# A change to a kernel

A Trainium2 kernel in raw Bass. Each change is traced through the code before it is run; then its result is given, and at the end why.

## The inputs

From the reference program:

~~~python
D_MODEL = 1024
BATCH = 1
SEQ = 256
DEPTH = 2
N_Q_HEADS = 8
N_KV_HEADS = 2
HEAD_DIM = 64
ATT_WIDTH = N_Q_HEADS * HEAD_DIM
KV_WIDTH = N_KV_HEADS * HEAD_DIM
WINDOW = 128
BLOCK = 128
ROT_DIM = HEAD_DIM // 4
ROPE_THETA = 500000.0
CONV_WIDTH = D_MODEL - ATT_WIDTH
CONV_GROUPS = 8
CONV_K = 3
MIX_WIDTH = ATT_WIDTH + CONV_WIDTH
Q_END = ATT_WIDTH
K_END = Q_END + KV_WIDTH
V_END = K_END + KV_WIDTH
B_END = V_END + CONV_WIDTH
C_END = B_END + CONV_WIDTH
IN_WIDTH = C_END + CONV_WIDTH
D_FF_DENSE = 2816
N_EXPERTS = 8
TOP_K = 2
D_FF_EXPERT = 3584
N_DENSE = (DEPTH + 1) // 2
N_MOE = DEPTH // 2
EPS = 1e-5
NEG_INF = -1e30
kernel_name = "hybrid_swa_shortconv_moe_encoder"
_drawn_inputs = setup_inputs
def setup_inputs(seed: int = 0) -> dict:
    key = jax.random.key(seed)
    ks = jax.random.split(key, 20)
    f32 = jnp.float32
    def nrm(k, shape, fan_in):
        return jax.random.normal(k, shape, f32) * (fan_in ** -0.5)
    def gain(k, shape):
        return 1.0 + 0.05 * jax.random.normal(k, shape, f32)
    x = jax.random.normal(ks[0], (BATCH, SEQ, D_MODEL), f32)
    positions = jnp.broadcast_to(jnp.arange(SEQ, dtype=jnp.int32), (BATCH, SEQ))
    return {
        "x": x,
        "positions": positions,
        "mix_norm_g": gain(ks[1], (DEPTH, D_MODEL)),
        "w_in": nrm(ks[2], (DEPTH, D_MODEL, IN_WIDTH), D_MODEL),
        "conv_w": nrm(ks[3], (DEPTH, CONV_K, CONV_WIDTH), CONV_K),
        "sink": 0.5 * jax.random.normal(ks[4], (DEPTH, N_Q_HEADS), f32),
        "att_out_g": gain(ks[5], (DEPTH, ATT_WIDTH)),
        "conv_out_g": gain(ks[6], (DEPTH, CONV_WIDTH)),
        "w_out": nrm(ks[7], (DEPTH, MIX_WIDTH, D_MODEL), MIX_WIDTH),
        "ffn_norm_g": gain(ks[8], (DEPTH, D_MODEL)),
        "dense_w_gate": nrm(ks[9], (N_DENSE, D_MODEL, D_FF_DENSE), D_MODEL),
        "dense_w_up": nrm(ks[10], (N_DENSE, D_MODEL, D_FF_DENSE), D_MODEL),
        "dense_w_down": nrm(ks[11], (N_DENSE, D_FF_DENSE, D_MODEL), D_FF_DENSE),
        "router_w": nrm(ks[12], (N_MOE, D_MODEL, N_EXPERTS), D_MODEL),
        "moe_w_gate": nrm(ks[13], (N_MOE, N_EXPERTS, D_MODEL, D_FF_EXPERT), D_MODEL),
        "moe_w_up": nrm(ks[14], (N_MOE, N_EXPERTS, D_MODEL, D_FF_EXPERT), D_MODEL),
        "moe_w_down": nrm(ks[15], (N_MOE, N_EXPERTS, D_FF_EXPERT, D_MODEL), D_FF_EXPERT),
        "final_norm_g": gain(ks[16], (D_MODEL,)),
    }
def setup_inputs(seed=0):
    import zlib
    import numpy as np
    out = dict(_drawn_inputs(seed))
    spreads = {}
    factors = {'sink': 6.027}
    for name, (base, spread) in spreads.items():
        noise = np.random.default_rng([zlib.crc32(name.encode()), seed]).standard_normal(out[name].shape)
        drawn = base * np.exp(spread * noise) if base else spread * noise
        out[name] = jnp.asarray(drawn.astype(out[name].dtype))
    for name, factor in factors.items():
        out[name] = (out[name] * factor).astype(out[name].dtype)
    return out
~~~

## The kernel

This version passes the check below. Parts that the changes do not touch are left out, as marked.

~~~python
from contextlib import ExitStack
import numpy as np
import concourse.bass as bass
from concourse import mybir
ALU = mybir.AluOpType
ACT = mybir.ActivationFunctionType
AX = mybir.AxisListType.X
F32 = mybir.dt.float32
F32R = mybir.dt.float32r
I32 = mybir.dt.int32
U32 = mybir.dt.uint32
P = 128
D = 1024
KT = D // P
SEQ = 256
NT = SEQ // P
NH, NKV, HD = 8, 2, 64
# ... lines 18 to 23 left out
HR = ROT // 2
# ... lines 25 to 29 left out
NE = 8
# ... lines 31 to 130 left out
GROUPS = {(p, w): sorted((Group(p, w, i) for i in range(group_count(p, w))), key=lambda g: g.wide)
# ... lines 132 to 243 left out
ANY_PARTS = ((slice(0, P), slice(0, P * HALF_TILES[1])), (slice(0, 64), slice(P * HALF_TILES[1], P * HALF_TILES[0])))
# ... lines 245 to 249 left out
def build_trunk(nc, x_d, pos_d, mix_g, w_in, conv_w, sink, att_g, conv_g, w_out, ffn_g, dg, du, dd,
                router, eg, eu, ed, final_g, out_d):
    ctx = ExitStack()
    with ctx:
        def sb(name, shape, dt=F32):
            return ctx.enter_context(nc.sbuf_tensor(name, shape, dt))
        front = ExitStack()
        def front_sb(name, shape, dt=F32):
            return front.enter_context(nc.sbuf_tensor(name, shape, dt))
        def sem(name):
            return ctx.enter_context(nc.semaphore(name))
        bank = [ctx.enter_context(nc.psum_tensor(f"bank{i}", [P, 512], F32)) for i in range(8)]
        x = sb("x", [P, NT, D])
        xn = sb("xn", [P, NT, D])
# ... lines 264 to 267 left out
        before = sb("before", [P, P])
        iota = sb("iota", [P, SEQ])
# ... lines 270 to 277 left out
        eps = sb("eps", [P, 1])
        table_warm = sb("table_warm", [P, 1])
# ... lines 280 to 286 left out
        ss_part = sb("ss_part", [P, NT, 2])
        std = sb("std", [P, NT])
        rstd = sb("rstd", [P, NT])
# ... lines 290 to 300 left out
        rden = sb("rden", [P, NT, NH])
        top = sb("top", [P, NT, 8])
        topi = sb("topi", [P, NT, 8], U32)
        topf = sb("topf", [P, NT, 2])
        gdiff = sb("gdiff", [P, NT])
        gexp = sb("gexp", [P, NT])
        gden = sb("gden", [P, NT])
# ... lines 308 to 313 stand in the diff
        gate_of = sb("gate_of", [P, NT, NE])
        keys = sb("keys", [P, NE])
        at_rank = sb("at_rank", [P, NE, NE])
        picked = sb("picked", [P, 2, NT, NE, NE])
        slot_r = sb("slot_r", [P, NT, NE])
        gate_r = sb("gate_r", [P, NT, NE])
        over = sb("over", [P, NE])
        over_any = sb("over_any", [P, 1])
        order = sb("order", [P, NE], U32)
# ... lines 323 to 341 left out
        eights = front_sb("eights", [P, P], F32R)
# ... lines 343 to 346 left out
        def sb_in(stack, name, shape, dt=F32):
            return stack.enter_context(nc.sbuf_tensor(name, shape, dt))
# ... lines 349 to 367 left out
            at_wide_hi = sb_in(one, "at_wide_hi", [P, 2, 512], F32R)
            at_wide_lo = sb_in(one, "at_wide_lo", [P, 2, 512], F32R)
        at_late = sb("at_late", [P, 2048])
        yt = sb("yt", [P, 2, D])
        gselT = sb("gselT", [P, 2, SEQ])
        sel_buf = sb("sel_buf", [P, NT * SEQ])
        gsel = sb("gsel", [P, 2, NT, P])
        nsink = sb("nsink", [P, 2, NH])
        last_acts = sb("last_acts", [P, KT * plain_slots(NP - 1)])
        def flat(u):
            k = SLOT[u]
            if k < SLOTS_FIRST:
                return ring[:, k, :]
            return ring_after[:, (k - SLOTS_FIRST) * UCOLS:(k - SLOTS_FIRST + 1) * UCOLS]
        def by_rows(u, cols=BN):
            return flat(u).rearrange("p (k n) -> p k n", n=cols)
        def turn_order(cols):
            return cols.rearrange("p (j t) -> p t j", j=32)
# ... lines 386 to 415 left out
        z = xn[:, :, 0:CW]
        bb = xn[:, :, CW:D]
# ... lines 418 to 434 left out
        sumsq_done, ms_done, std_done, rstd_done = (
            sem("sumsq_done"), sem("ms_done"), sem("std_done"), sem("rstd_done"))
# ... lines 437 to 452 left out
        silu_done, gated_done, gT_done, atTh_done, atTl_done = (
            sem("silu_done"), sem("gated_done"), sem("gT_done"), sem("atTh_done"), sem("atTl_done"))
        router_ready, route_turned, route_x_act, route_x_dve = (
            sem("router_ready"), sem("route_turned"), sem("route_x_act"), sem("route_x_dve"))
        slots_done, g_turned, last_half = sem("slots_done"), sem("g_turned"), sem("last_half")
        dense_half = sem("dense_half")
# ... lines 459 to 464 stand in the diff
        ring_in = [sem(f"ring_in{n}") for n in range(SLOTS_AFTER)]
        unit_used = sem("unit_used")
        w_hi_done, w_lo_done, w_used = sem("w_hi_done"), sem("w_lo_done"), sem("w_used")
        sel_done, gsel_done = sem("sel_done"), sem("gsel_done")
        first_gather, first_lo, first_plain = sem("first_gather"), sem("first_lo"), sem("first_plain")
        gathered_hi = sem("gathered_hi")
# ... lines 471 to 475 left out
        last_rows, moe_done = sem("last_rows"), sem("moe_done")
        y_last, final_sumsq = sem("y_last"), sem("final_sumsq")
# ... lines 478 to 497 left out
        def gained(t, c):
            half = slice(512 * c, 512 * c + 512)
            return xn[:, t, half], x[:, t, half], gain_rows[:, half]
# ... lines 501 to 509 left out
        LOGITS = (7, 0)
        KEY, RANKS, GAIN = 6, 1, 5
# ... lines 512 to 523 left out
        def _(sp):
            for t in range(NT):
                sp.dma_start(x[:, t, :], x_d[0, t * P:(t + 1) * P, :]).then_inc(x_in[t], 16)
            def mixer_loads(layer):
# ... lines 528 to 531 left out
                for name, _, buf, _ in MIX_UNITS:
# ... lines 533 to 538 left out
                    if name.startswith("out"):
                        c = int(name[3])
                        cc = slice(c * 512, (c + 1) * 512)
# ... lines 542 to 577 left out
            sp.wait_ge(order_done, 1)
            loaded = {}
            def expert(r):
                if r not in loaded:
                    loaded[r] = sp.value_load(order[0:1, r:r + 1], min_val=0, max_val=NE - 1)
# ... lines 583 to 592 left out
            def gate_up_loads(first, r, b, w_v, blocks):
                cols = FE // blocks
                e, kk = expert(r), UCOLS // cols
                own = slice(cols * b, cols * b + cols)
# ... lines 597 to 624 left out
            for t in range(NT):
                for c in range(2):
                    half = slice(c * 512, (c + 1) * 512)
                    sp.wait_ge(final_done, 2 * t + c + 1)
                    sp.dma_start(out_d[0, t * P:(t + 1) * P, half], xn[:, t, half]).then_inc(stored, 16)
            sp.wait_ge(stored, 64)
        @block.gpsimd
        def _(pool):
            n = 0
            def link(ins):
                nonlocal n
                n += 1
                ins.then_inc(pool_done, 1)
# ... lines 638 to 651 left out
            link(nc.gpsimd.memset(eps[:, :], EPS))
# ... lines 653 to 656 left out
            link(nc.gpsimd.affine_select(out=mask[:, 0, :], in_=mask[:, 0, :], compare_op=ALU.is_ge, fill=NEG,
                                         base=WINDOW, pattern=[[-1, SEQ]], channel_multiplier=1))
            link(nc.gpsimd.affine_select(out=mask[:, 1, :], in_=mask[:, 1, :], compare_op=ALU.is_ge, fill=NEG,
# ... lines 660 to 662 left out
            link(nc.gpsimd.iota(iota[:, :], [[1, SEQ]], base=0, channel_multiplier=0,
                                allow_small_or_imprecise_dtypes=True))
            link(nc.gpsimd.iota(down_from[:, :], [[-1, NE]], base=NE - 1, channel_multiplier=0,
# ... lines 666 to 678 left out
        def _(act):
            def copy(out, in_, **kw):
                return nc.scalar.activation(out, in_, ACT.Copy, **kw)
            def split_hi(n, src, ring, width=PW):
# ... lines 683 to 685 left out
                if len(src.shape) == 3:
                    out = out.rearrange("p (k c) -> p k c", k=src.shape[1])
                elif len(src.shape) == 4:
                    out = out.rearrange("p (k g c) -> p k g c", k=src.shape[1], g=src.shape[2])
# ... lines 690 to 704 left out
            def norm_stats(n, changed):
                halves = [(t, c) for c in range(2) for t in range(NT)] if n in (1, 3) else \
                    [(t, c) for t in range(NT) for c in range(2)]
                for i, (t, c) in enumerate(halves):
# ... lines 709 to 718 left out
                    nc.scalar.activation(prob[:, 1024 * t + 512 * c:1024 * t + 512 * c + 512] if n == 3 else xn[:, t, half], x[:, t, half], ACT.Square,
                                         accum_out=ss_part[:, t, c:c + 1]).then_inc(sumsq_done, 1)
                act.wait_ge(ms_done, n + 1)
                nc.scalar.activation(std[:, :], ss[:, :], ACT.Sqrt).then_inc(std_done, 1)
# ... lines 723 to 743 left out
            def exps(layer, t):
                for n, b in enumerate(SCORE_BANKS):
                    act.wait_ge(masked_done, 4 * (2 * layer + t) + n + 1)
                    for i in range(2):
                        h = 2 * b + i
                        nc.scalar.activation(prob[:, h * 256:(h + 1) * 256], bank[b][:, i * SEQ:(i + 1) * SEQ], ACT.Exp,
                                             bias=nmx[:, t, h:h + 1], scale=HD ** -0.5,
                                             accum_out=psums[:, t, h:h + 1]).then_inc(exp_done, 1)
# ... lines 752 to 760 left out
            def mixer(layer):
# ... lines 762 to 775 left out
                act.wait_ge(rstd_done, 2 * layer + 1)
                for t in range(NT):
                    copy(qkv[:, t, 0:AW].rearrange("p (c g d) -> p g c d", g=NKV, d=HD),
                         bank[4 + t][:, :].rearrange("p (g c d) -> p g c d", g=NKV, d=HD),
                         scale=rstd[:, t:t + 1]).then_inc(qkv_out, 1)
# ... lines 781 to 785 left out
                for t in range(NT):
                    copy(qkv[:, t, AW:QKV], bank[6 + t][:, 0:256], scale=rstd[:, t:t + 1]).then_inc(qkv_out, 1)
                pieces(12, 14)
                used(9)
                for t in range(NT):
                    copy(z[:, t, :], bank[4 + t][:, :], scale=rstd[:, t:t + 1]).then_inc(c_out, 1)
# ... lines 792 to 806 left out
                for t in range(NT):
                    copy(bb[:, t, :], bank[4 + t][:, :], scale=rstd[:, t:t + 1]).then_inc(b_out, 1)
# ... lines 809 to 817 left out
                nc.scalar.activation(sq, yc, ACT.Square).then_inc(sq_done, 1)
# ... lines 819 to 823 left out
                nc.scalar.activation(prob[:, 0:1024], attT, ACT.Square).then_inc(attss_done, 1)
                nc.scalar.activation(table_warm[:, :], eps[:, :], ACT.Sqrt)
                pieces(22, 24)
                act.wait_ge(cms_done, layer + 1)
                nc.scalar.activation(std_a[:, :], bank[CMS][:, NT:2 * NT], ACT.Sqrt, bias=eps[:, 0:1],
                                     scale=1.0 / AW)
                nc.scalar.activation(std_c[:, :], bank[CMS][:, 0:NT], ACT.Sqrt, bias=eps[:, 0:1],
# ... lines 831 to 840 left out
            def dense():
# ... lines 842 to 845 left out
                def silus(h, first, wait_free=True):
# ... lines 847 to 849 left out
                    else:
                        act.wait_ge(rstd_done, 2)
                    for t in range(NT):
                        ins = nc.scalar.activation(silu[:, t, :], bank[gu_bank(h) + t][:, 0:HALF], ACT.Silu,
                                                   scale=rstd[:, t:t + 1])
# ... lines 855 to 972 left out
            def experts_of_any_size():
                for s in range(ANY_NS + 1):
# ... lines 975 to 982 left out
                    if s < ANY_NS:
                        for g in range(GT):
                            act.wait_ge(all_gu_done, GT * s + g + 1)
                            for rows, cols in ANY_PARTS:
                                ins = nc.scalar.activation(g_silu[rows, cols], bank[0][rows, cols], ACT.Silu)
                            ins.then_inc(all_silu_done, 1)
# ... lines 989 to 1004 stand in the diff
                with act.If(over_size < 1):
                    experts_by_size()
                    last_norm()
                with act.Else():
                    experts_of_any_size()
                    last_norm()
# ... lines 1011 to 1015 left out
            copy(table_warm[:, :], ident[:, 0:1])
# ... lines 1017 to 1021 left out
            act.wait_ge(gdiff_done, 1)
            for t in range(NT):
                nc.scalar.activation(gexp[:, t:t + 1], gdiff[:, t:t + 1], ACT.Exp,
                                     scale=rstd[:, t:t + 1]).then_inc(gexp_done, 1)
            experts()
        @block.vector
        def _(dve):
            steps = [0]
            def link(ins):
                steps[0] += 1
                ins.then_inc(dve_step, 1)
                dve.wait_ge(dve_step, steps[0])
            v = nc.vector
            def split_lo(n, src, ring, width=PW):
                dve.wait_ge(hi_done, n + 1)
                out, h = lo[:, ring, 0:width], hi[:, ring, 0:width]
                if len(src.shape) == 3:
                    out, h = (a.rearrange("p (k c) -> p k c", k=src.shape[1]) for a in (out, h))
                elif len(src.shape) == 4:
                    out, h = (a.rearrange("p (k g c) -> p k g c", k=src.shape[1], g=src.shape[2]) for a in (out, h))
                v.tensor_tensor(out, src, h, ALU.subtract).then_inc(lo_done, 1)
# ... lines 1043 to 1052 left out
            def norm_scale(n):
                dve.wait_ge(sumsq_done, 4 * (n + 1))
                link(v.tensor_tensor(ss[:, :], ss_part[:, :, 0], ss_part[:, :, 1], ALU.add))
                v.tensor_scalar(ss[:, :], ss[:, :], 1.0 / D, EPS, ALU.mult, ALU.add).then_inc(ms_done, 1)
                dve.wait_ge(std_done, n + 1)
                v.reciprocal(rstd[:, :], std[:, :]).then_inc(rstd_done, 1)
                dve.wait_ge(rstd_done, n + 1)
            def norm_lo(n, gain, banks):
                if n > 0:
                    dve.wait_ge(xThi_first, 2 * n)
                    for k in range(2):
                        v.scalar_tensor_tensor(out=act_lo[:, k, 0:P], in0=bank[FIRST_TURN[n]][:, k * P:k * P + P],
                                               scalar=gain[:, k:k + 1], in1=act_hi[:, k, 0:P],
                                               op0=ALU.mult, op1=ALU.subtract).then_inc(xTlo_first, 1)
                for k in range(KT):
                    dve.wait_ge(xThi_done, KT * n + 2 * (k // 2) + 2)
                    if n > 0 and k < 2:
                        v.scalar_tensor_tensor(out=act_lo[:, k, P:SEQ], in0=bank[banks[0]][:, k * SEQ + P:k * SEQ + SEQ],
                                               scalar=gain[:, k:k + 1], in1=act_hi[:, k, P:SEQ],
                                               op0=ALU.mult, op1=ALU.subtract).then_inc(xTlo_done, 1)
                        continue
                    v.scalar_tensor_tensor(out=act_lo[:, k, :], in0=bank[banks[k // 2]][:, (k % 2) * 256:(k % 2) * 256 + 256],
                                           scalar=gain[:, k:k + 1], in1=act_hi[:, k, :],
                                           op0=ALU.mult, op1=ALU.subtract).then_inc(xTlo_done, 1)
                    if n == 0 and k == 1:
                        mix_pieces(0, 0, 1)
            def rope_angles():
# ... lines 1080 to 1085 left out
                shape = [P, NT, HR]
                link(v.tensor_tensor(ang[:, :, :], pos_f[:, :].unsqueeze(2).to_broadcast(shape),
                                     inv_freq[:, :].unsqueeze(1).to_broadcast(shape), ALU.mult))
# ... lines 1089 to 1093 left out
                for f, quarter in ((0, 0.25), (1, 0.0)):
                    w = turns[:, f]
                    link(v.tensor_scalar(w, ang[:, :, :], 1.0 / two_pi, quarter, ALU.mult, ALU.add))
                    link(v.tensor_scalar(w, w, big, None, ALU.add))
                    link(v.tensor_scalar(w, w, big, None, ALU.subtract))
                    r = cs[:, f]
                    link(v.scalar_tensor_tensor(out=r, in0=w, scalar=-c1, in1=ang[:, :, :], op0=ALU.mult, op1=ALU.add))
                    link(v.scalar_tensor_tensor(out=r, in0=w, scalar=-c2, in1=r, op0=ALU.mult, op1=ALU.add))
                    link(v.scalar_tensor_tensor(out=r, in0=w, scalar=-c3, in1=r, op0=ALU.mult, op1=ALU.add))
                    if f == 0:
                        link(v.tensor_scalar(r, r, float(np.pi / 2), None, ALU.add))
                    ins = v.tensor_scalar(w, r, 3.1415925, -3.1415925, ALU.min, ALU.max)
                ins.then_inc(trig_arg, 1)
            def rope(layer):
# ... lines 1108 to 1115 left out
                shape = [P, NT, NH + NKV, HR]
                for t in range(NT):
                    cos = cs[:, 0, t].unsqueeze(1).to_broadcast([P, NH + NKV, HR])
                    sin = cs[:, 1, t].unsqueeze(1).to_broadcast([P, NH + NKV, HR])
# ... lines 1120 to 1122 left out
                v.tensor_tensor(x1, rope_t[:, 0], rope_t[:, 1], ALU.subtract)
                v.tensor_tensor(x2, rope_t[:, 2], rope_t[:, 3], ALU.add).then_inc(rope_done, 1)
            def masked_scores(layer, t):
                i = 2 * layer + t
                edge = slice(P, SEQ) if t == 0 else slice(0, P)
                for n, b in enumerate(SCORE_BANKS):
                    dve.wait_ge(scores_done, 4 * i + n + 1)
                    two = slice(2 * b, 2 * b + 2)
                    two_heads = bank[b][:, :].rearrange("p (h n) -> p h n", h=2)
                    link(v.tensor_tensor(two_heads[:, :, edge], two_heads[:, :, edge],
                                         mask[:, t, edge].unsqueeze(1).to_broadcast([P, 2, P]), ALU.add))
# ... lines 1134 to 1137 left out
                v.tensor_tensor(sinkd[:, t, :], sink_sb[:, layer, :], nmx[:, t, :], ALU.add).then_inc(sinkd_done, 1)
            def denominators(layer, t):
                dve.wait_ge(exp_done, (NH + 1) * (2 * layer + t + 1))
                link(v.tensor_tensor(den[:, t, :], psums[:, t, :], esink[:, t, :], ALU.add))
                v.reciprocal(rden[:, t, :], den[:, t, :]).then_inc(rden_done, 1)
# ... lines 1143 to 1151 left out
            def mixer(layer):
# ... lines 1153 to 1178 left out
                for t in range(NT):
                    v.scalar_tensor_tensor(out=z[:, t, :], in0=bank[6 + t][:, :], scalar=rstd[:, t:t + 1],
# ... lines 1181 to 1188 left out
                for w in (1, 2):
                    for k in range(CT):
                        ins = v.scalar_tensor_tensor(out=yc[:, k, :], in0=zT[:, k, w:w + SEQ],
                                                     scalar=cw[:, layer, w, k:k + 1], in1=yc[:, k, :],
                                                     op0=ALU.mult, op1=ALU.add)
# ... lines 1194 to 1196 left out
                for b in range(2):
                    c = slice(2 * b, 2 * b + 2)
                    v.tensor_tensor(yc[:, c, :], yc[:, c, :], bank[4 + b][:, :].rearrange("p (c n) -> p c n", c=2),
                                    ALU.mult).then_inc(yc_done, 1)
                for k in range(CT):
                    dve.wait_ge(mixhi_done, 4 * layer + k + 1)
                    v.scalar_tensor_tensor(out=act_lo[:, 4 + k, :], in0=yc[:, k, :], scalar=g_conv[:, layer, k:k + 1],
                                           in1=act_hi[:, 4 + k, :], op0=ALU.mult, op1=ALU.subtract).then_inc(mixlo_done, 1)
                divided(layer, 0)
                divided(layer, 1)
                for k in range(4):
                    dve.wait_ge(atthi_done, 4 * layer + k + 1)
                    v.scalar_tensor_tensor(out=act_lo[:, k, :], in0=attT[:, k, :], scalar=g_att[:, layer, k:k + 1],
                                           in1=act_hi[:, k, :], op0=ALU.mult, op1=ALU.subtract).then_inc(attlo_done, 1)
                dve.wait_ge(sq_done, layer + 1)
                v.tensor_reduce(sq_sum, sq.rearrange("p k n -> p n k"), AX, ALU.add).then_inc(sq_summed, 1)
                dve.wait_ge(attss_done, layer + 1)
                v.tensor_reduce(asq_sum, prob[:, 0:1024].rearrange("p (k n) -> p n k", k=4), AX,
                                ALU.add).then_inc(asq_summed, 1)
                pieces(22, 24)
                dve.wait_ge(cstd_done, layer + 1)
                v.reciprocal(rstd_a[:, :], std_a[:, :])
                v.reciprocal(rstd_c[:, :], std_c[:, :]).then_inc(rstds_done, 1)
                pieces(24, 26)
                def add_out(c, t, part, scale):
                    xs = x[:, t, c * 512:(c + 1) * 512]
                    return v.scalar_tensor_tensor(out=xs, in0=bank[OUT_BANKS[c][part] + t][:, :], scalar=scale[:, t:t + 1],
                                                  in1=xs, op0=ALU.mult, op1=ALU.add)
# ... lines 1225 to 1260 left out
            def router_parts():
                v.tensor_scalar(eights[:, :], ones[:, :], float(NE), None, ALU.mult)
                v.tensor_scalar(down_part[:, :], down_from[:, :], 1.0 / (NE * P), None, ALU.mult)
                v.tensor_reduce(fold[:, :], ident[:, :].rearrange("p (g e) -> p e g", g=4)[:, 0:NE, :], AX, ALU.add)
                dve.wait_ge(router_in, 16)
                dve.wait_ge(g_turned, 1)
                v.tensor_tensor(rout[:, :, 0:NE], rout[:, :, 0:NE],
                                bank[GAIN][:, 0:KT].unsqueeze(2).to_broadcast([P, KT, NE]),
# ... lines 1269 to 1277 left out
            def dense():
                b0 = DENSE_BASE
                def gate(h, half):
                    dve.wait_ge(silu_done, h + 1)
                    for t in range(NT):
                        ins = v.scalar_tensor_tensor(out=gated[:, 2 * half + t, :], in0=bank[gu_bank(h) + t][:, HALF:BLK],
                                                     scalar=rstd[:, t:t + 1], in1=silu[:, t, :],
                                                     op0=ALU.mult, op1=ALU.mult)
                    ins.then_inc(gated_done, 1)
                def turned(h, half):
                    dve.wait_ge(atTh_done, h + 1)
                    v.tensor_tensor(at_lo[half][:, :], bank[TURN_BANKS[half]][:, :], at_hi[half][:, :],
                                    ALU.subtract).then_inc(atTl_done, 1)
# ... lines 1291 to 1319 left out
                for t in range(NT):
# ... lines 1321 to 1324 left out
                    for c in range(2):
                        xs = x[:, t, c * 512:(c + 1) * 512]
                        v.tensor_tensor(xs, xs, bank[3 + 2 * t + c][:, :], ALU.add).then_inc(x_changed, 1)
            def route():
                for t in range(NT):
                    dve.wait_ge(logT_done, t + 1)
                    v.tensor_copy(logT[:, t, :], bank[LOGIT_T[t]][:, 0:P]).then_inc(logT_out, 1)
                dve.wait_ge(sumsq_done, 16)
                link(v.tensor_tensor(ss[:, :], ss_part[:, :, 0], ss_part[:, :, 1], ALU.add))
                v.tensor_scalar(ss[:, :], ss[:, :], 1.0 / D, EPS, ALU.mult, ALU.add).then_inc(ms_done, 1)
                logits = [bank[LOGITS[t]][:, 0:NE] for t in range(NT)]
                for t in range(NT):
                    dve.wait_ge(logits_done, t + 1)
# ... lines 1338 to 1361 stand in the diff
                ranks = bank[RANKS][:, 0:NT * NE].rearrange("p (t e) -> p t e", t=NT)
                link(v.scalar_tensor_tensor(out=rank1[:, :, :], in0=ranks, scalar=1.0, in1=chosen[:, :, :].bitcast(F32),
                                            op0=ALU.add, op1=ALU.mult))
                link(v.tensor_scalar(slots[:, :, :], rank1[:, :, :], 1.0, None, ALU.subtract))
                for t in range(NT):
                    ins = v.tensor_tensor(picked[:, 0, t], at_rank[:, :, :],
                                          slots[:, t, :].unsqueeze(1).to_broadcast([P, NE, NE]), ALU.mult)
                link(ins)
                link(v.tensor_reduce(slot_r[:, :, :], picked[:, 0], AX, ALU.add))
                dve.wait_ge(rstd_done, 4)
                build_sel(0)
                dve.wait_ge(gexp_done, 2)
                link(v.tensor_scalar(gden[:, :], gexp[:, :], 1.0, None, ALU.add))
                link(v.reciprocal(gates[:, :, 0], gden[:, :]))
                link(v.tensor_tensor(gates[:, :, 1], gates[:, :, 0], gexp[:, :], ALU.mult))
                for c in range(2):
                    for t in range(NT):
                        ins = v.tensor_scalar(gsum[:, c, t, :], oneh[:, c, t, :], gates[:, t, c:c + 1], None, ALU.mult)
                link(ins)
                link(v.tensor_tensor(gate_of[:, :, :], gsum[:, 0], gsum[:, 1], ALU.add))
                for t in range(NT):
                    ins = v.tensor_tensor(picked[:, 1, t], at_rank[:, :, :],
                                          gate_of[:, t, :].unsqueeze(1).to_broadcast([P, NE, NE]), ALU.mult)
                link(ins)
                link(v.tensor_reduce(gate_r[:, :, :], picked[:, 1], AX, ALU.add))
            def build_sel(p):
                a = 0
                for r in PAIRS[p]:
                    for t in range(NT):
                        ins = v.tensor_scalar(sel[:, t, a:a + CAPS[r]], iota[:, 0:CAPS[r]], slot_r[:, t, r:r + 1],
                                              rstd[:, t:t + 1], ALU.is_equal, ALU.mult)
                    a += CAPS[r]
                ins.then_inc(sel_done, 1)
            def experts_by_size():
                def build_gsel(p):
                    for w in range(2):
                        r = PAIRS[p][w]
                        for g in GROUPS[p, w]:
                            for t in range(NT):
                                ins = v.tensor_scalar(gsel[:, g.tile, t, g.row:g.row + g.n],
                                                      iota[:, g.first_slot:g.first_slot + g.n], slot_r[:, t, r:r + 1],
                                                      gate_r[:, t, r:r + 1], ALU.is_equal, ALU.mult)
                    ins.then_inc(gsel_done, 1)
                def add_rows(q, b):
                    t, c = q // 2, q % 2
                    xs = x[:, t, c * 512:(c + 1) * 512]
                    return v.tensor_tensor(xs, xs, bank[b][:, :], ALU.add)
                def extra(p, n):
# ... lines 1410 to 1420 left out
                    else:
                        m = pair_slots(q)
                        k = slice(2 * a, 2 * a + 2)
                        got = bank[7][:, 0:2 * m].rearrange("p (k n) -> p k n", k=2)
                        if wide_pair(q):
# ... lines 1426 to 1428 left out
                            v.tensor_tensor(w_acts_lo[:, k, :], got[:, :, 0:WIDE], w_acts_hi[:, k, :], ALU.subtract)
# ... lines 1430 to 1444 left out
                def lo_pieces(what, u, q0=0, q1=4):
                    i = (u - FIRST_UNIT[what, 0]) % UNITS
                    for q in range(q0, q1):
# ... lines 1448 to 1450 left out
                        v.tensor_tensor(w_lo[:, n % WP, 0:b - a], flat(u)[:, a:b], w_hi[:, n % WP, 0:b - a],
                                        ALU.subtract).then_inc(w_lo_done, 1)
                def turned_lo(s, j):
                    n = P * HALF_TILES[j]
                    dve.wait_ge(at_done, wide_turned(s, j))
                    v.tensor_tensor(at_wide_lo[:, j, 0:n], bank[2][:, 0:n], at_wide_hi[:, j, 0:n],
                                    ALU.subtract).then_inc(at_lo_done, 1)
# ... lines 1458 to 1478 left out
                for c in range(4):
                    dve.wait_ge(first_plain, c + 1)
                    k = slice(2 * c, 2 * c + 2)
                    got = bank[FIRST_BANKS[c]][:, 0:2 * m].rearrange("p (k n) -> p k n", k=2)
                    v.tensor_tensor(wide_acts[0][1][:, k, :], got[:, :, 0:WIDE], wide_acts[0][0][:, k, :],
                                    ALU.subtract).then_inc(first_lo, 1)
# ... lines 1485 to 1538 left out
                for q, b in enumerate(LAST_BANKS):
                    dve.wait_ge(last_rows, q + 1)
                    add_rows(q, b).then_inc(moe_done, 1)
            def experts_of_any_size():
                pieces_to = -1
                for s in range(ANY_NS + 1):
                    if s < ANY_NS:
                        if s > 0:
                            dve.wait_ge(all_gathered, 4 * s)
                        for t in range(NT):
                            ins = v.tensor_scalar(all_sel[:, t, :], iota[:, :], slot_r[:, t, any_rank(s):any_rank(s) + 1],
                                                  rstd[:, t:t + 1], ALU.is_equal, ALU.mult)
                        ins.then_inc(all_sel_done, 1)
                    if s > 0:
# ... lines 1553 to 1555 left out
                        for h in range(2):
                            for t in range(NT):
                                ins = v.tensor_scalar(gsel[:, h, t, :], iota[:, h * P:(h + 1) * P], slot_r[:, t, r:r + 1],
                                                      gate_r[:, t, r:r + 1], ALU.is_equal, ALU.mult)
# ... lines 1560 to 1567 left out
                        for q in range(4):
# ... lines 1569 to 1571 left out
                            ins = v.tensor_tensor(xs, xs, bank[3 + q][:, :], ALU.add)
                            ins.then_inc(all_added if s < ANY_NS else moe_done, 1)
# ... lines 1574 to 1585 left out
            def last_norm():
                def final_sum(t):
                    dve.wait_ge(final_sumsq, 2 * (t + 1))
                    v.tensor_tensor(ss[:, t:t + 1], ss_part[:, t, 0:1], ss_part[:, t, 1:2], ALU.add).then_inc(ms_done, 1)
                def final_rstd(t):
                    dve.wait_ge(std_done, 5 + t)
# ... lines 1592 to 1623 left out
        def _(pe):
            mm, tr = nc.tensor.matmul, nc.tensor.transpose
# ... lines 1626 to 1688 left out
            def out_pieces(layer, c, j0, j1):
                for j in range(j0, j1):
# ... lines 1691 to 1693 left out
                    for i in range(2):
# ... lines 1695 to 1698 left out
                        for t in range(NT):
                            tt = slice(t * P, (t + 1) * P)
# ... lines 1701 to 1703 left out
            def last_out_piece(layer):
# ... lines 1705 to 1708 left out
                for t in range(NT):
                    for i in range(2):
                        c, tt = slice(i * 512, (i + 1) * 512), slice(t * P, (t + 1) * P)
# ... lines 1712 to 1715 left out
            def scores(layer, t):
                for c in range(4):
                    for g in range(NKV):
                        b, i = 2 * g + c // 2, c % 2
                        rows = slice(HD * g, HD * g + HD)
                        ins = mm(bank[b][:, i * SEQ:(i + 1) * SEQ], qT[rows, c, t * P:(t + 1) * P],
# ... lines 1722 to 1732 left out
            def values(layer, t):
# ... lines 1734 to 1737 left out
                for kt in range(NT):
                    for g in range(NKV):
                        c = AW + KVW + HD * g
                        four = probT[:, 1024 * g:1024 * g + 1024].rearrange("p (h k q) -> p k h q", h=4, k=NT)
                        ins = mm(bank[6 + t][HD * g:HD * g + HD, :], qkv[:, kt, c:c + HD], four[:, kt],
                                 start=kt == 0, stop=kt == 1)
                ins.then_inc(av_done, 1)
            def spread_rden(layer, t):
# ... lines 1746 to 1748 left out
                for k in range(4):
                    for g in range(NKV):
                        ins = mm(bank[SPREAD_BANKS[t]][HD * g:HD * g + HD, k * P:(k + 1) * P],
                                 rden[:, t, 4 * g + k:4 * g + k + 1].to_broadcast([P, HD]), ident[:, :],
                                 start=True, stop=True)
                ins.then_inc(rden_spread, 1)
            def mixer(layer):
# ... lines 1756 to 1806 left out
                for i, sums in enumerate((sq_sum, asq_sum)):
                    for t in range(NT):
                        c = i * NT + t
                        ins = mm(bank[CMS][:, c:c + 1], sums[:, t * P:(t + 1) * P], ones[:, 0:1], start=True, stop=True)
# ... lines 1811 to 1832 left out
            def route_logits(c, t):
# ... lines 1834 to 1837 left out
                for g in range(4):
                    k = 4 * c + g
                    ins = mm(bank[LOGIT_T[t]][32 * g:32 * g + 32, 0:P], rout[:, k, :], xT_route[:, k, t, :],
                             start=c == 0, stop=c == 1)
                return ins
            def gu_pieces(first, ring, tiles, norm=None):
                for q in range(0 if norm is None else 1, 4):
                    pe.wait_ge(lo_done, first + q + 1)
                    r = (ring + q) % RING
                    for i in range(2):
                        k = 2 * q + i
                        c = slice(i * BLK, (i + 1) * BLK)
# ... lines 1850 to 1855 left out
            def down_products(ring, q, half, tile, last):
                b, col, step = tile
                r = (ring + q) % RING
                tt = slice(col + q * step, col + q * step + P)
                for c in range(2):
                    cc = slice(c * 512, (c + 1) * 512)
# ... lines 1862 to 1877 left out
            def clear(banks):
                for b in banks:
                    ins = mm(bank[b][:, :], zeros[:, 0:P], zeros[:, :], start=True, stop=True)
                return ins
            def dense():
                b0 = DENSE_BASE
                outs = [(3 + 2 * t, t * P, NT * P) for t in range(NT)]
                def gu(h, first, ring):
                    if h > 1:
                        pe.wait_ge(gated_done, 1 if h == 2 else h)
                    tiles = [(gu_bank(h) + t, slice(t * P, (t + 1) * P)) for t in range(NT)]
# ... lines 1889 to 1918 left out
            def route():
                for t in range(NT):
                    route_turn(1, t, 11 + t)
                for t in range(NT):
                    route_logits(1, t).then_inc(logT_done, 1)
                mm(bank[KEY][:, 0:NE], eights[:, :], down_part[:, :], start=True, stop=False)
# ... lines 1925 to 1933 stand in the diff
                mm(r[:, NE:2 * NE], before[:, :], to[1], start=False, stop=True).then_inc(slots_done, 1)
            def landed(u):
                if u == 0:
                    for q in range(4):
                        pe.wait_ge(first_in[q], 16)
                else:
                    pe.wait_ge(ring_in[SLOT[u]], LANDED[u])
            def experts_by_size():
                def gather(p, c, b, ins=None):
                    m = pair_slots(p)
                    for i in range(2):
                        k = 2 * c + i
                        for t in range(NT):
                            ins = mm(bank[b][:, i * m:(i + 1) * m], xn[:, t, k * P:(k + 1) * P], sel[:, t, 0:m],
                                     start=t == 0, stop=t == 1)
                    return ins
                def rows(p, tile, q, b, start=True, stop=True):
                    m, t, c = tile_rows(p, tile), q // 2, q % 2
                    return mm(bank[b][:, :], gselT[0:m, tile, t * P:(t + 1) * P], yt[0:m, tile, c * 512:(c + 1) * 512],
# ... lines 1953 to 1991 left out
                def products(s, what, i, some=None):
# ... lines 1993 to 2000 left out
                    for g in small if some is None else some:
# ... lines 2002 to 2008 left out
                        for kl in range(kk):
                            k, w = i * kk + kl, by_rows(u, cols)[:, kl, :]
                            w = w.rearrange("p (a j) -> p a j", a=4)
                            for c in range(4):
                                ins = mm(bank[b][32 * c:32 * c + 32, 0:n], acts[STEPS[s][0]][:, k, g.col:g.col + 32],
# ... lines 2014 to 2027 left out
                def wide_down(s, i):
# ... lines 2029 to 2031 left out
                    for q in range(4):
# ... lines 2033 to 2039 left out
                        for c, g in parts:
                            at = 0 if f == 3 else c * 512
                            cc = slice(at, at + 512)
# ... lines 2043 to 2048 left out
                def down(s, between=None):
# ... lines 2050 to 2057 left out
                    if b == 0 and w == 0:
                        for z in joint_banks(p):
                            mm(bank[z][:, :], zeros[:, 0:P], zeros[:, :], start=True, stop=True)
                    small = small_groups(s)
                    tiles = block_tiles(p)
                    for i in range(units_of(s)):
# ... lines 2064 to 2068 left out
                        for g in small:
                            own = g.acc not in joint_banks(p)
                            for f in range(tiles):
                                for c in range(4):
# ... lines 2073 to 2075 left out
                                    ins = mm(bank[g.acc][32 * c:32 * c + 32, g.acc_col:g.acc_col + 256],
# ... lines 2077 to 2258 left out
~~~

## The check

Each version is built for the chip and then run in the instruction-level simulator with its race detector on. The run must end, and the outputs must be finite and agree with the reference within bounds. A version can fail by a data race, a semaphore race, a deadlock, NaN or inf, wrong values, a read of memory that it has not written, or a refusal by the build. The simulator fills memory that was never written with NaN and refuses most reads of bytes that still belong to an earlier tile. The race detector takes semaphore waits and drains, with what follows from them, as order. Queue order serves between TensorE's matmuls and transposes, except in the row-tile case below; on another engine it does not order a compute instruction's write after an earlier compute instruction's read, whatever the distance. It also counts as data races, when nothing orders them, two engines on one PSUM bank and 32-partition quadrant, reads included; two matmuls from different row tiles of one tiling mode into one bank and quadrant; and two Pool instructions in which different Q7 cores both read or both write the same 16 partitions, the cores being counted from each operand's start partition. A wait on an engine's compute instruction covers its earlier compute instructions. Most reads of SBUF or PSUM bytes last written under another tensor's name are refused, padding included.

## Change 1, to the kernel above

~~~diff
--- before.py
+++ after.py
@@ -308,6 +308,7 @@
         gates = sb("gates", [P, NT, 2])
         oneh = sb("oneh", [P, 2, NT, NE])
         chosen = sb("chosen", [P, NT, NE], F32R)
+        at_least = sb("at_least", [P, NT, NE], F32R)
         gsum = sb("gsum", [P, 2, NT, NE])
         rank1 = sb("rank1", [P, NT, NE])
         slots = sb("slots", [P, NT, NE])
@@ -459,6 +460,7 @@
         logits_done, gdiff_done, gexp_done, chosen_done, rank_done = (
             sem("logits_done"), sem("gdiff_done"), sem("gexp_done"), sem("chosen_done"), sem("rank_done"))
         plan_done = sem("plan_done")
+        at_least_done = sem("at_least_done")
         logT_done, logT_out = sem("logT_done"), sem("logT_out")
         order_done = sem("order_done")
         first_in = [sem(f"first_in{q}") for q in range(4)]
@@ -989,16 +991,22 @@
                             act.wait_ge(all_turn_done, GT * s + g + 1)
                             copy(g_at[g][:, 0:ANY_COLS], bank[2][:, 0:ANY_COLS]).then_inc(all_at_done, 1)
             def last_norm():
-                nc.scalar.activation(table_warm[:, :], eps[:, :], ACT.Sqrt)
-                for t in range(NT):
-                    for c in range(2):
-                        half = slice(c * 512, (c + 1) * 512)
-                        act.wait_ge(moe_done, 2 * t + c + 1)
-                        nc.scalar.activation(xn[:, t, half], x[:, t, half], ACT.Square,
-                                             accum_out=ss_part[:, t, c:c + 1]).then_inc(final_sumsq, 1)
+                def squares(t, c):
+                    half = slice(c * 512, (c + 1) * 512)
+                    act.wait_ge(moe_done, 2 * t + c + 1)
+                    nc.scalar.activation(xn[:, t, half], x[:, t, half], ACT.Square,
+                                         accum_out=ss_part[:, t, c:c + 1]).then_inc(final_sumsq, 1)
+                def root(t):
                     act.wait_ge(ms_done, 5 + t)
                     nc.scalar.activation(std[:, t:t + 1], ss[:, t:t + 1], ACT.Sqrt, bias=eps[:, 0:1],
                                          scale=1.0 / D).then_inc(std_done, 1)
+                nc.scalar.activation(table_warm[:, :], eps[:, :], ACT.Sqrt)
+                squares(0, 0)
+                squares(0, 1)
+                squares(1, 0)
+                root(0)
+                squares(1, 1)
+                root(1)
             def experts():
                 act.wait_ge(plan_done, 1)
                 over_size = act.value_load(plan[0:1, 0:1], min_val=0, max_val=1)
@@ -1338,24 +1346,27 @@
                     ins = v.max(top[:, t, :], logits[t])
                 link(ins)
                 for t in range(NT):
+                    ins = v.tensor_scalar(at_least[:, t, :], logits[t], top[:, t, 1:2], None, ALU.is_ge)
+                ins.then_inc(at_least_done, 1)
+                for t in range(NT):
                     ins = v.max_index(topi[:, t, :], top[:, t, :], logits[t])
                 link(ins)
+                v.tensor_tensor(gdiff[:, :], top[:, :, 1], top[:, :, 0], ALU.subtract).then_inc(gdiff_done, 1)
+                key = bank[KEY][:, 0:NE]
+                dve.wait_ge(rank_done, 1)
+                link(v.max(keys[:, :], key))
+                v.max_index(order[:, :], keys[:, :], key).then_inc(order_done, 1)
                 link(v.tensor_copy(topf[:, :, :], topi[:, :, 0:2]))
                 shape = [P, 2, NT, NE]
                 link(v.tensor_tensor(oneh[:, :, :, :], iota[:, 0:NE].unsqueeze(1).unsqueeze(1).to_broadcast(shape),
                                      topf[:, :, :].rearrange("p t c -> p c t").unsqueeze(3).to_broadcast(shape),
                                      ALU.is_equal))
                 v.tensor_tensor(chosen[:, :, :], oneh[:, 0], oneh[:, 1], ALU.add).then_inc(chosen_done, 1)
-                dve.wait_ge(std_done, 4)
-                v.reciprocal(rstd[:, :], std[:, :]).then_inc(rstd_done, 1)
-                v.tensor_tensor(gdiff[:, :], top[:, :, 1], top[:, :, 0], ALU.subtract).then_inc(gdiff_done, 1)
-                key = bank[KEY][:, 0:NE]
-                dve.wait_ge(rank_done, 1)
-                link(v.max(keys[:, :], key))
-                v.max_index(order[:, :], keys[:, :], key).then_inc(order_done, 1)
                 link(v.tensor_tensor(over[:, :], keys[:, :], limits[:, :], ALU.is_ge))
                 link(v.tensor_reduce(over_any[:, :], over[:, :], AX, ALU.max))
                 v.tensor_copy(plan[:, :], over_any[:, :]).then_inc(plan_done, 1)
+                dve.wait_ge(std_done, 4)
+                v.reciprocal(rstd[:, :], std[:, :]).then_inc(rstd_done, 1)
                 v.tensor_tensor(at_rank[:, :, :], key.unsqueeze(1).to_broadcast([P, NE, NE]),
                                 keys[:, :].unsqueeze(2).to_broadcast([P, NE, NE]), ALU.is_equal)
                 dve.wait_ge(slots_done, 1)
@@ -1925,9 +1936,10 @@
                 for t in range(NT):
                     pe.wait_ge(logT_out, t + 1)
                     mm(bank[LOGITS[t]][:, 0:NE], logT[:, t, :], fold[:, :], start=True, stop=True).then_inc(logits_done, 1)
+                pe.wait_ge(at_least_done, 1)
+                mm(bank[KEY][:, 0:NE], eights[:, :], at_least[:, 0, :], start=False, stop=False)
+                mm(bank[KEY][:, 0:NE], eights[:, :], at_least[:, 1, :], start=False, stop=True).then_inc(rank_done, 1)
                 pe.wait_ge(chosen_done, 1)
-                mm(bank[KEY][:, 0:NE], eights[:, :], chosen[:, 0, :], start=False, stop=False)
-                mm(bank[KEY][:, 0:NE], eights[:, :], chosen[:, 1, :], start=False, stop=True).then_inc(rank_done, 1)
                 r, to = bank[RANKS], [chosen[:, t, :].bitcast(F32) for t in range(NT)]
                 mm(r[:, 0:NE], before[:, :], to[0], start=True, stop=True)
                 mm(r[:, NE:2 * NE], ones[:, :], to[0], start=True, stop=False)
~~~

### Trace

1. Hunks in order.
   - (a) New SBUF tensor `at_least` [P, NT, NE] F32R, 64 bytes a partition.
   - (b) New semaphore `at_least_done`.
   - (c) `last_norm` on ScalarE: the loop becomes `squares`/`root`, ordered squares(0,0), (0,1), (1,0), root(0), squares(1,1), root(1). It touches `xn`, `ss_part`, `std`, `moe_done`, `ms_done`, `final_sumsq` and `std_done`.
   - (d) `route` on VectorE: `at_least` is built from the logits banks 7 and 0; `gdiff`, `keys` and `order` move up; the `std_done` wait and the reciprocal into `rstd` move below `plan`.
   - (e) `route` on TensorE: the two KEY matmuls (bank 6) take `at_least` and wait on `at_least_done`; the wait on `chosen_done` now precedes only the RANKS matmuls.

2. Hunk (a): who writes `at_least` before TensorE reads it? Two `tensor_scalar` instructions, t = 0 and t = 1, write 8 columns each, and the second carries `.then_inc(at_least_done, 1)`. TensorE does `pe.wait_ge(at_least_done, 1)`. A wait on an engine's compute instruction covers its earlier compute instructions, so both halves are ordered. Every byte read has been written under that name. Growth of 64 bytes is small.

3. Are the operands legal? `logits[t]` is the one PSUM tensor input. `top[:, t, 1:2]` is a pointer scalar from SBUF, and the Trainium skill's PSUM page says pointer scalars do not count towards the limit of one PSUM tensor input. The output holds 0.0 or 1.0, exact in F32R. The matmul pairs F32R `eights` with F32R `at_least`, as it paired it with F32R `chosen`. `top` comes from `v.max`, whose second trip is under `link`, so `dve.wait_ge(dve_step, ...)` covers both trips before the compare.

4. Does `is_ge` give the same counts? `top[:, t, 1]` is the second largest logit of each token, so the compare marks the two largest. `chosen` marked `topi[:, :, 0:2]`, the same two when no logits tie. For drawn float logits the key sums agree.

5. Hunk (b): `at_least_done` has one increment, by VectorE, and one wait at value 1. No other increment can meet it.

6. Hunk (c), counts. `final_sumsq` still rises in the order (0,0), (0,1), (1,0), (1,1), so `dve.wait_ge(final_sumsq, 2 * (t + 1))` means 2 for t = 0 and 4 for t = 1, as needed. Could squares(1,0) wait for ever on `moe_done` 3 ahead of root(0)? In the sized path all four adds, `add_rows(q, b).then_inc(moe_done, 1)`, stand in the expert code ahead of the final norm on VectorE and do not need root(0). In the any-size path the four increments come at the last s, also before it. No cycle follows.

7. Hunk (c), memory. squares(1,0) writes `xn[:, 1, 0:512]` and `ss_part[:, 1, 0:1]`. Final work on t = 0 uses `xn[:, 0, ...]` and column 0 of `ss` and `std`, so the bytes are disjoint. root(1) waits on `ms_done` 6, which follows `final_sumsq` 4. The left-out body of `last_norm` on VectorE is not needed for this.

8. Hunk (e): does the chain close? VectorE increments `at_least_done` before `dve.wait_ge(rank_done, 1)`. TensorE then issues both KEY matmuls and increments `rank_done`. VectorE continues to `chosen` and increments `chosen_done`, which TensorE needs only afterwards for bank 1. No circular wait arises. `max_index` may still be reading banks 7 and 0 while TensorE writes bank 6, which is a different bank. While VectorE reads `key` in bank 6, TensorE's printed work goes to bank 1.

9. Hunk (d), the upper half. `topf` reads `topi`, covered by the `link(ins)` after `max_index`. `gdiff` reads `top`, already linked. `max_index` into `order` reads `keys` after a link. `over` reads `keys` likewise. These moves are ordered.

10. Hunk (d), the lower half: which waits went along with the moved `rstd` lines? In the version before, the VectorE order was the reciprocal into `rstd` with `rstd_done`, then `gdiff` with `gdiff_done`. Now `gdiff_done` is incremented right after `max_index`, and the reciprocal comes after `plan`. On ScalarE the reader is:
   - `act.wait_ge(gdiff_done, 1)`
   - `nc.scalar.activation(gexp[:, t:t + 1], gdiff[:, t:t + 1], ACT.Exp, scale=rstd[:, t:t + 1]).then_inc(gexp_done, 1)`

   Earlier, `gdiff_done` at 1 covered the earlier reciprocal on the same engine, so the read of `rstd` was ordered. After the change it covers only up to `gdiff`.

11. Does something else order the reciprocal before `gexp`? The reciprocal must first pass `rank_done`, several linked steps, `plan_done` and `std_done` 4. `rstd_done` 4 is awaited by VectorE itself before `build_sel(0)`, which does nothing for ScalarE. The next printed ScalarE wait, `act.wait_ge(plan_done, 1)`, stands inside `experts()`, after `gexp`, and the plan also precedes the reciprocal. ScalarE's own `std` activation only enables the reciprocal and does not follow it.

12. Lines 1011 to 1015 and 1017 to 1021 of the ScalarE code are left out. A wait on `rstd_done` 4 there would close the gap, but none is printed, and the former order did not need one.

13. The consequence: both `gexp` trips read `rstd` columns 0 and 1 while VectorE's reciprocal writes the same [P, 2] bytes with no order between them. ScalarE would probably read the dense layer's `rstd`, so the gates would be finite but scaled wrongly. The race detector meets the unordered pair before any output comparison. The later `gden` waits on `gexp_done` 2, which comes after the conflict.

14. Weighing: the semaphores terminate, the new operand is legal and written in time, and the KEY and final-norm moves hold. The one fault found is the `rstd` read in `gexp`, left without its ordering wait on every schedule the printed lines allow. The forecast is a data race between VectorE's reciprocal and ScalarE's `gexp`, with wrong gate values as the secondary effect; an unprinted wait is the only reservation.

Verdict before the run: it fails with a data race (chance of passing: 9 in 100).

### Result

The version failed with a data race.

~~~text
RaceCondition: Single-core race (core 0)
WRITE(rstd) without proper synchronization with prior op READ(rstd) which is Activation instruction #309, but this WRITE is only synchronized with Activation instructions through #308.
Prior Instruction I-2177 : ACT Activation wait:S[gdiff_done]>=1 out=[dt.float32@gexp_set:[[2, 128], [1, 1]]] in=[dt.float32@gdiff_set:[[2, 128], [1, 1]], 0, dt.float32@rstd_set:[[2, 128], [1, 1]], 0] func=ActivationFunctionType.Exp  update:S[gexp_done]++1
Current Instruction I-4575 : DVE Reciprocal wait:S[std_done]>=4 out=[dt.float32@rstd_set:[[2, 128], [1, 2]]] in=[dt.float32@std_set:[[2, 128], [1, 2]]]  update:S[rstd_done]++1
~~~

## Trying a fix

Step 10 found this fault: Activation #309 (I-2177), the `gexp` read of `rstd` waiting only on `gdiff_done` 1, against Reciprocal I-4575, which waits on `std_done` 4 and is ordered with Activations through #308. A ScalarE wait on `rstd_done` 4 restores the order.

~~~diff
--- before.py
+++ after.py
@@ -1029,4 +1029,5 @@
             norm_stats(3, 12)
             act.wait_ge(gdiff_done, 1)
+            act.wait_ge(rstd_done, 4)
             for t in range(NT):
                 nc.scalar.activation(gexp[:, t:t + 1], gdiff[:, t:t + 1], ACT.Exp,
~~~

The reciprocal supplies the fourth `rstd_done`, the count VectorE itself awaits before `build_sel(0)`, so both `gexp` reads now follow the write. ScalarE must have issued its fourth `std_done` earlier, as the old order already required, and nothing before the reciprocal needs `gexp_done`, so no cycle is seen. The residual risk is a hidden fault: `order_done` now precedes the `std_done` wait, and its loads into reused memory rest on left-out lines. Chance of passing: 85 in 100.

The patched version passed the check.

The run confirms that a ScalarE wait on `rstd_done` 4 closes the race, and the check found no second fault behind it; the patched version was not run on a chip. It is a cure, and the late reciprocal of the change stays. With it `gexp` is ordered after the `keys`, `order` and `plan` steps. Moving the `std_done` wait and the reciprocal back above `gdiff` would also restore the order. The forecast's remark on loads into reused memory guessed at left-out lines.

## Why change 1 failed

The deciding rule is the check's: a wait on an engine's compute instruction covers its earlier compute instructions, not later ones. In the original kernel the reciprocal stood before the `gdiff` subtract on VectorE, so the one ScalarE wait served for both operands of the `ACT.Exp`.

A chip would be harmed as well: the Trainium skill's architecture page says that the engines run in parallel and synchronise only through semaphores, so `gexp` can take the stale scale and give finite, wrong gates (the values are not run).

The trace in hindsight. The forecast was right. Steps 10 and 11 decided it.

Step 13 is false where it says "the dense layer's `rstd`". The dense layer uses `rstd_done` 2, and the mixer of layer 1 waits on 2 * 1 + 1 = 3, so the stale value is that mixer norm's; the router's is 4.

Step 12 rested on left-out lines; the message settles that no wait there orders the pair.

To carry over. When an instruction is moved later, past another that carries a semaphore increment, list each access on other engines to the bytes it reads or writes that was ordered after it only by a wait on that semaphore.
